# A change to a kernel

A Trainium2 kernel in Tile. Each change is traced through the code before it is run; then its result is given, and at the end why.

## The inputs

From the reference program:

~~~python
D_MODEL = 1024
BATCH = 1
SEQ = 1024
DEPTH = 1
CHUNK = 64
Q_BLOCK = 128
POOL_WIDTH = D_MODEL // 2
POOL_WINDOWS = (2, 4, 8, 16)
N_POOL_GROUPS = len(POOL_WINDOWS)
POOL_GROUP = POOL_WIDTH // N_POOL_GROUPS
SB_HEAD_DIM = 64
SB_HEADS = (D_MODEL // 2) // SB_HEAD_DIM
SB_WIDTH = SB_HEADS * SB_HEAD_DIM
IN_WIDTH = POOL_WIDTH + 3 * SB_WIDTH
N_BRANCHES = 2
D_FF = 4 * D_MODEL
RMS_EPS = 1e-6
kernel_name = "hybrid_pool_stickbreak_block"
_drawn_inputs = setup_inputs
def setup_inputs(seed: int = 0) -> dict:
    key = jax.random.key(seed)
    ks = jax.random.split(key, 20)
    f32 = jnp.float32
    nrm = lambda k, shape, fan_in: jax.random.normal(k, shape, f32) * (fan_in ** -0.5)
    gain = lambda k, n: 1.0 + 0.02 * jax.random.normal(k, (n,), f32)
    return {
        "x": jax.random.normal(ks[0], (BATCH, SEQ, D_MODEL), f32),
        "g_pre_mix": gain(ks[1], D_MODEL),
        "w_in": nrm(ks[2], (D_MODEL, IN_WIDTH), D_MODEL),
        "w_pool_mix": nrm(ks[3], (N_POOL_GROUPS, POOL_GROUP, POOL_GROUP), POOL_GROUP),
        "pool_scale": gain(ks[4], POOL_WIDTH),
        "w_br_pool": nrm(ks[5], (POOL_WIDTH, D_MODEL), POOL_WIDTH),
        "w_br_sb": nrm(ks[6], (SB_WIDTH, D_MODEL), SB_WIDTH),
        "w_gate": nrm(ks[7], (D_MODEL, N_BRANCHES * D_MODEL), D_MODEL),
        "b_gate": 0.01 * jax.random.normal(ks[8], (N_BRANCHES * D_MODEL,), f32),
        "w_out": nrm(ks[9], (D_MODEL, D_MODEL), D_MODEL),
        "g_post_mix": gain(ks[10], D_MODEL),
        "g_pre_mlp": gain(ks[11], D_MODEL),
        "w_up": nrm(ks[12], (D_MODEL, D_FF), D_MODEL),
        "w_down": nrm(ks[13], (D_FF, D_MODEL), D_FF),
        "g_post_mlp": gain(ks[14], D_MODEL),
    }
def setup_inputs(seed=0):
    import zlib
    import numpy as np
    out = dict(_drawn_inputs(seed))
    spreads = {}
    factors = {'g_pre_mix': 3.071,
     'pool_scale': 13.29,
     'b_gate': 23.428,
     'g_post_mix': 10.557,
     'g_pre_mlp': 37.414,
     'g_post_mlp': 60.537}
    for name, (base, spread) in spreads.items():
        noise = np.random.default_rng([zlib.crc32(name.encode()), seed]).standard_normal(out[name].shape)
        drawn = base * np.exp(spread * noise) if base else spread * noise
        out[name] = __import__('jax').numpy.asarray(drawn.astype(out[name].dtype))
    for name, factor in factors.items():
        out[name] = (out[name] * factor).astype(out[name].dtype)
    return out
~~~

## The kernel

This version passes the check below. Parts that the changes do not touch are left out, as marked.

~~~python
import concourse.bass as bass
import concourse.tile as tile
from concourse import mybir
F32 = mybir.dt.float32
F32R = mybir.dt.float32r
BF16 = mybir.dt.bfloat16
AF = mybir.ActivationFunctionType
ALU = mybir.AluOpType
PSUM = bass.MemoryType.PSUM
DRAM = bass.MemoryType.DRAM
VS = 33
LAG = 4
P = 128
H = 512
NK = 8
EPS = 1e-6
TABLES = "natural_log_exp_and_others"
N_U, N_QK, N_V, N_G, N_BR, N_OUT, N_UP, N_DN = 4, 8, 4, 16, 8, 8, 32, 32
O_U = 0
O_QK = O_U + N_U
O_V = O_QK + N_QK
O_G = O_V + N_V
O_BR = O_G + N_G
O_OUT = O_BR + N_BR
O_UP = O_OUT + N_OUT
O_DN = O_UP + N_UP
N_W = O_DN + N_DN
V_PRE_MIX, V_POST_MIX, V_PRE_MLP, V_POST_MLP, V_PSC, V_BG, N_VEC = 0, 8, 16, 24, 32, 36, 52
class Block:
    def __init__(self, tc, x, w, wmix, vec, eye, eyeb, maskb, rcnt, out):
        self.tc, self.nc = tc, tc.nc
        self.x, self.w, self.wmix, self.vec, self.out = x, w, wmix, vec, out
        self.consts = (eye, eyeb, maskb, rcnt)
        self.sched = []
        self.next_prep = 0
        self.prepped = {}
        self.side, self.side_at, self.steps = None, None, 0
        self.pin = False
        self.cut = 1024
        self.marks = []
    def prep(self, key, g, slot=None, pieces=(), load=None):
        nc = self.nc
        raw = self.wp.tile([P, 1024], F32, name="wraw", tag="wraw", bufs=2)
        if slot is None:
            hi = self.wp.tile([P, 1024], F32R, name="whi", tag="whi", bufs=3)
            lo = self.wp.tile([P, 1024], F32R, name="wlo", tag="wlo", bufs=3)
        else:
            if slot % 2 == 0:
                t = self.hp.tile([P, 4, 1024], F32R, name="stash", tag=f"h2_lo{slot // 2}")
                self.stash[slot] = t[:, 0, :], t[:, 1, :]
                self.stash[slot + 1] = t[:, 2, :], t[:, 3, :]
            hi, lo = self.stash[slot]
        edges = [0] + list(pieces) + [1024]
        for a, b in zip(edges, edges[1:]):
            c = slice(a, b)
            nc.sync.dma_start(raw[:, c], self.w[g][:, c])
            if load is not None:
                load()
            n = min(b - a, self.cut)
            for i in range(a, b, n):
                c = slice(i, i + n)
                nc.scalar.copy(hi[:, c], raw[:, c])
                nc.vector.tensor_sub(lo[:, c], raw[:, c], hi[:, c].bitcast(F32))
        self.prepped[key] = (hi, lo)
    def weights(self, key, ahead=1):
        i = self.order_at[key]
        while self.next_prep <= min(i + ahead, len(self.order) - 1):
            k, g = self.order[self.next_prep][:2]
            self.prep(k, g, *self.order[self.next_prep][2:])
            self.next_prep += 1
        return self.prepped[key]
    def set_order(self, order):
        self.order = order
        self.order_at = {o[0]: i for i, o in enumerate(order)}
        assert len(self.order_at) == len(order)
    def mm3(self, ps, terms, first=True, last=True):
        nc = self.nc
        n = len(terms)
        for i, (wh, wl, rh, rl) in enumerate(terms):
            if self.pin and len(self.marks) >= LAG:
                with self.tc.issue_after(self.marks[-LAG].ins):
                    nc.tensor.matmul(ps, wh, rh, start=first and i == 0, stop=False)
            else:
                nc.tensor.matmul(ps, wh, rh, start=first and i == 0, stop=False)
            nc.tensor.matmul(ps, wh, rl, start=False, stop=False)
            nc.tensor.matmul(ps, wl, rh, start=False, stop=last and i == n - 1)
    def dense_steps(self, ps, wt, rhs, c0=0, cn=H):
        wh, wl = wt
        rh, rl = rhs
        for k in range(NK):
            a, b, c = slice(k * P, k * P + P), slice(c0, c0 + cn), (k == 0, k == NK - 1)
            self.mm3(ps, [(wh[:, a], wl[:, a], rh[:, k, b], rl[:, k, b])], *c)
            self.tick()
            yield
    def dense(self, ps, wt, rhs, c0=0, cn=H):
        for _ in self.dense_steps(ps, wt, rhs, c0, cn):
            pass
    def beside(self, gen):
        self.side, self.steps = gen, 0
        self.side_at = next(gen, None)
    def tick(self):
        self.steps += 1
        while self.side_at is not None and self.steps >= self.side_at:
            self.side_at = next(self.side, None)
    def finish_side(self):
        while self.side_at is not None:
            self.side_at = next(self.side, None)
    def rstd(self, ms, pool, tmp, n=H, bufs=2, out=None):
        nc = self.nc
        y = out if out is not None else pool.tile([P, H], F32, name="ny", tag="ny", bufs=bufs)[:, :n]
        b = pool.tile([P, H], F32, name="nb", tag=tmp[0], bufs=tmp[1])[:, :n]
        if self.table_inst is not None:
            with self.tc.issue_after(self.table_inst):
                nc.scalar.activation(y, ms, AF.Ln, bias=self.eps)
        else:
            nc.scalar.activation(y, ms, AF.Ln, bias=self.eps)
        nc.scalar.activation(y, y, AF.Exp, scale=-0.5)
        nc.vector.scalar_tensor_tensor(out=b, in0=ms, scalar=EPS, in1=y, op0=ALU.add, op1=ALU.mult)
        nc.vector.tensor_mul(b, b, y)
        nc.vector.scalar_tensor_tensor(out=y, in0=b, scalar=-3.0, in1=y, op0=ALU.add, op1=ALU.mult)
        return y
    def split_gain(self, src, gain, r, hi, lo, pool):
        nc = self.nc
        n = src.shape[-1]
        f = pool.tile([P, H], F32, name="nf", tag="nf", bufs=4)[:, :n]
        nc.vector.scalar_tensor_tensor(out=f, in0=src, scalar=gain, in1=r, op0=ALU.mult, op1=ALU.mult)
        nc.scalar.copy(hi, f)
        nc.vector.tensor_sub(lo, f, hi.bitcast(F32))
    def build(self):
        tc, nc = self.tc, self.nc
        self.table_inst = None
        order = [(("u", g), O_U + g) for g in (0, 1, 2, 3)]
        order += [(("q", 0), O_QK), (("k", 0), O_QK + 1)]
        self.fill = {
            -1: [("g", 0)],
            0: [("g", 8), ("g", 1)],
# ... lines 137 to 144 left out
        }
        order += [(("v", 0, j), O_V + j) for j in range(2)]
        for h in range(-1, 9):
            for f in self.fill[h]:
                if f[0] == "v":
                    if f[1] == 0:
                        order += [(("v", 1, j), O_V + 2 + j) for j in range(2)]
                elif f[0] == "g":
                    if f[-1] != 1 or len(f) == 2:
                        order.append((f[:2], O_G + f[1]))
                else:
                    order.append((f, O_QK + 2 * f[1] + (f[0] == "k")))
        order += [(("br", e), O_BR + e) for e in range(8)]
        order += [(("out", 0, e), O_OUT + e) for e in range(8)]
        order += [(("out", 1, e), O_OUT + e) for e in (4, 3, 2, 1, 0)]
        for c in range(4):
            if c == 0:
                order += [(("up", c, f, 0), O_UP + f) for f in range(8)]
                order += [(("up", c, f, 1), O_UP + f) for f in (4, 3, 2, 1, 0)]
            else:
                order += [(("up", c, f), O_UP + 8 * c + f) for f in range(8)]
            if c == 3:
                order += [(("dn", c, e, 0), O_DN + 8 * c + e, e if e < 4 else None) for e in range(8)]
                order += [(("dn", c, 4, 1), O_DN + 8 * c + 4), (("dn", c, 5, 2), O_DN + 8 * c + 5)]
            else:
                order += [(("dn", c, e), O_DN + 8 * c + e) for e in range(8)]
        self.set_order(order)
        cp = tc.alloc_tile_pool(name="const", bufs=1, side="left")
        self.wp = tc.alloc_tile_pool(name="weights", bufs=1, side="left")
        self.big = tc.alloc_tile_pool(name="big", bufs=1, side="left")
        dp = tc.alloc_tile_pool(name="scratch", bufs=1, space=DRAM)
        self.gscr = [dp.tile([P, 1024], F32, name=f"gscr{i}") for i in range(16)]
        self.yscr = [[dp.tile([P, 1024], F32R, name=f"yscr{i}_{j}") for j in range(2)] for i in range(4)]
        self.stash = {}
        self.xscr = [[dp.tile([P, H], F32, name=f"xscr{h}_{e}") for e in range(8)] for h in range(2)]
        nc.scalar.preload_act_table_set(TABLES)
        self.ones = cp.tile([P, P], F32, name="ones")
        nc.vector.memset(self.ones, 1.0 / 1024.0)
        self.one1 = cp.tile([P, 1], F32, name="one1")
        nc.vector.memset(self.one1, 1.0)
        self.eps = cp.tile([P, 1], F32, name="eps")
        nc.vector.memset(self.eps, EPS)
        self.vt = cp.tile([P, N_VEC], F32, name="vt")
        nc.sync.dma_start(self.vt, self.vec)
        self.gn = cp.tile([P, 32], F32, name="gn")
        nc.vector.tensor_scalar(out=self.gn, in0=self.vt[:, 0:32], scalar1=-0.5, scalar2=None, op0=ALU.mult)
        self.eye = cp.tile([P, P], F32, name="eye")
        self.eyeb = cp.tile([P, P], BF16, name="eyeb")
        self.maskb = cp.tile([P, P], BF16, name="maskb")
        self.rcnt = cp.tile([P, 16], F32, name="rcnt")
        self.rp = tc.alloc_tile_pool(name="row", bufs=1, side="left")
        self.rb = [self.rp.tile([P, H], F32, name=f"rb{h}") for h in range(2)]
        self.rcol = cp.tile([P, NK], F32, name="rcol")
        edge = tc.alloc_tile_pool(name="edge", bufs=1, side="right")
        self.edge = edge.tile([P, 24], F32, name="edge")
        self.dps = tc.alloc_tile_pool(name="att_d", bufs=2, space=PSUM)
        self.zps = tc.alloc_tile_pool(name="att_z", bufs=1, space=PSUM)
# ... lines 202 to 204 left out
        self.phase_mlp()
        edge.release()
        for p in (self.rp, self.big, self.wp, cp, dp):
            p.release()
    def phase_in(self):
        tc, nc = self.tc, self.nc
        pa = tc.alloc_tile_pool(name="in_a", bufs=1, side="right")
        xs = [pa.tile([P, NK, H], F32, name=f"x{h}") for h in range(2)]
        def load(h, k, n):
            nc.sync.dma_start(xs[h][:, k : k + n, :], self.x[h][:, k : k + n, :])
        todo = [(0, 0, 1), (0, 1, 1), (0, 2, 2)]
        self.prep(*self.order[0], pieces=(256, 512), load=lambda: load(*todo.pop(0)))
        self.next_prep = 1
        self.weights(("u", 1), 0)
        load(0, 4, 2)
        load(0, 6, 2)
        self.weights(("u", 2), 0)
        for k in range(0, NK, 2):
            load(1, k, 2)
        for t, src in zip((self.eye, self.eyeb, self.maskb, self.rcnt), self.consts):
            nc.gpsimd.dma_start(t, src)
        self.hT = []
        accs = []
        for h in range(2):
            hi = self.big.tile([P, NK, H], F32R, name=f"hT_hi{h}", tag=f"big_hi{h}")
            lo = self.big.tile([P, NK, H], F32R, name=f"hT_lo{h}", tag=f"big_lo{h}")
            self.hT.append((hi, lo))
            acc = pa.tile([P, H], F32, name="acc", bufs=2)
            accs.append(acc)
# ... lines 234 to 240 left out
            for k in range(NK):
                sq = pa.tile([P, H], F32, name="sq", bufs=3) if k else acc
# ... lines 243 to 245 left out
        def stats(h):
            ms = self.zps.tile([P, H], F32, name="ms", tag="at" if h == 0 else "o", bufs=1)
            nc.tensor.matmul(ms, self.ones, accs[h], start=True, stop=True)
            self.rstd(ms, pa, ("sq", 3), out=self.rb[h])
            rt = self.zps.tile([P, H], F32, name="rt", tag="at", bufs=1)
            for j in range(4):
                nc.tensor.transpose(rt[:, j * P : j * P + P], self.rb[h][:, j * P : j * P + P], self.eye)
            nc.vector.tensor_copy(
                self.rcol[:, 4 * h : 4 * h + 4].rearrange("p (j o) -> p j o", o=1),
                rt.rearrange("p (j o) -> p j o", o=P)[:, :, 0:1],
            )
        z0 = self.zps.tile([P, 1024], F32, name="zu0", tag="z", bufs=2)
        z1 = self.zps.tile([P, 1024], F32, name="zu1", tag="z", bufs=2)
        d2 = [self.dps.tile([P, H], F32, name="du", tag="d") for _ in range(2)]
# ... lines 260 to 266 left out
        def stats_side():
            yield 2
            stats(0)
            yield 14
            stats(1)
# ... lines 272 to 278 left out
        pa.release()
        kw = dict(side="right", reuse_waits="tile")
        self.op = tc.alloc_tile_pool(name="oT", bufs=1, **kw)
        self.qp = tc.alloc_tile_pool(name="qk", bufs=1, **kw)
        self.vp = tc.alloc_tile_pool(name="v", bufs=1, **kw)
        pb = tc.alloc_tile_pool(name="in_b", bufs=1, **kw)
        self.sp = pb
        self.qk, self.v = {}, {}
        def u_out(g, ps):
            if g not in us:
                us[g] = self.op.tile([P, 1024], F32, name=f"u{g}", tag=f"oT{g}")
            for h, d in ps:
                nc.vector.tensor_mul(us[g][:, h * H : h * H + H], d, self.rb[h])
        wm = pb.tile([P, 4, P], F32, name="wm", tag="win", bufs=3)
        nc.gpsimd.dma_start(wm, self.wmix)
        wmh = pb.tile([P, 4, P], F32R, name="wmh")
        wml = pb.tile([P, 4, P], F32R, name="wml")
        nc.scalar.copy(wmh, wm)
        nc.vector.tensor_sub(wml, wm, wmh.bitcast(F32))
        def pool_group(g):
            u = us[g]
            cur = u
            for i in range(g + 1):
                sh = 1 << i
                nxt = pb.tile([P, 1024], F32, name="win", tag="win", bufs=3)
# ... lines 304 to 313 left out
        def pool_mix(g, cur):
            sc = self.vt[:, V_PSC + g : V_PSC + g + 1]
            yl = us[g]
            ph = pb.tile([P, 1024], F32R, name="ph")
            pq = pb.tile([P, 1024], F32R, name="pq")
            nc.scalar.copy(ph, cur)
            nc.vector.tensor_sub(pq, cur, ph.bitcast(F32))
            for h in range(2):
                c = slice(h * H, h * H + H)
                d = self.zps.tile([P, H], F32, name="dm", tag=("o", "at")[h], bufs=1)
# ... lines 324 to 333 left out
        for h in range(2):
            d = self.dps.tile([P, H], F32, name="du", tag="d")
# ... lines 336 to 350 left out
        pb.release()
    def run(self, gen):
        for _ in gen:
            pass
    def job_qk(self, kind, p, h):
        nc = self.nc
        d = self.dps.tile([P, H], F32, name="dqk", tag="d")
        if (kind, p) not in self.qk:
            self.qk[(kind, p)] = [
                self.qp.tile([P, 1024], F32R, name=f"{kind}{2 * p + i}", tag=kind, bufs=3) for i in range(2)
# ... lines 361 to 365 left out
        s = self.sp.tile([P, H], F32, name="qs", tag="gs", bufs=2)
# ... lines 367 to 371 left out
        if kind == "q" and h == 1:
            sw = []
            for i in range(2):
                s = self.qp.tile([P, 1024], F32R, name=f"qs{2 * p + i}", tag="qs", bufs=3)
# ... lines 376 to 379 left out
    def job_v(self, grp):
        nc = self.nc
        w = [self.weights(("v", grp, j), 1 - j) for j in range(2)]
        for t in (7, 6, 5, 4, 3, 2, 1, 0):
            d = self.dps.tile([P, H], F32, name="dv", tag="d")
# ... lines 385 to 394 left out
            v = self.vp.tile([P, 4, P], F32R, name=f"v{grp}_{t}", tag="v", bufs=12)
# ... lines 396 to 402 left out
    def job_gate(self, i, h):
        nc = self.nc
        d = self.dps.tile([P, H], F32, name="dg", tag="d")
        yield from self.dense_steps(d, self.weights(("g", i)), self.hT[h])
        s = self.sp.tile([P, H], F32, name="gs", tag="gs", bufs=2)
        nc.vector.tensor_mul(s, d, self.rb[h])
        nc.gpsimd.dma_start(self.gscr[i][:, h * H : h * H + H], s)
    def fillers(self, h):
        out = []
        for f in self.fill[h]:
            if f[0] == "v":
                if f[1] == 0:
                    self.vg = self.job_v(1)
                out.append([self.vg, f[2] - f[1], f[2] == 32])
            elif f[0] == "g":
                out += [[self.job_gate(f[1], hf), 8, True] for hf in f[2:] or range(2)]
            else:
                out += [[self.job_qk(f[0], f[1], hf), 8, True] for hf in range(2)]
        return out
    def att_scores(self, h, i):
# ... lines 423 to 426 left out
        z = self.zps.tile([P, 1024], F32, name="z", tag="z", bufs=2)
# ... lines 428 to 439 left out
        tl = self.tp.tile([P, 1024], F32, name="T", tag="T", bufs=4)
        t, zz = tl[:, :w], z[:, :w]
        nc.scalar.activation(t, zz, AF.Abs)
        nc.scalar.activation(t, t, AF.Exp, scale=-1.0)
# ... lines 444 to 450 left out
    def att_out(self, h, g, a):
        nc = self.nc
        o = self.zps.tile([P, 256], F32, name="o", tag="o", bufs=1)
        hd = (h % 4) * P
        for m in range(g + 1):
            diag = m == g
            at = self.zps.tile([P, H], F32, name="at", tag="at", bufs=1)
            hi = self.tp.tile([P, H], F32R, name="ahi", tag="ahi", bufs=2)
            lo = self.tp.tile([P, H], F32R, name="alo", tag="alo", bufs=2)
# ... lines 460 to 478 left out
        u = self.sp.tile([P, 256], F32, name="ou", tag="ou", bufs=1)
        nc.scalar.copy(u[64:128, :], o[64:128, :])
        nc.vector.tensor_add(self.oT[h // 2][b : b + 64, g * 256 : g * 256 + 256], o[0:64, :], u[64:128, :])
    def pump(self, share):
        self.credit += share
        while self.credit >= 1.0 and self.queue:
            self.credit -= 1.0
            self.advance()
        if not self.queue:
            self.credit = 0.0
    def advance(self):
        item = self.queue[0]
        next(item[0])
        item[1] -= 1
        if item[1] == 0:
            if item[2]:
                self.run(item[0])
            self.queue.pop(0)
    def phase_attention(self):
        tc, nc = self.tc, self.nc
        self.oT = [self.op.tile([P, 1024], F32, name=f"oT{p}", tag=f"oT{p}") for p in range(4)]
        kw = dict(side="right", reuse_waits="tile")
        self.tp = tc.alloc_tile_pool(name="att", bufs=1, **kw)
        self.sp = tc.alloc_tile_pool(name="att_s", bufs=1, **kw)
# ... lines 503 to 506 left out
        prev = None
# ... lines 508 to 536 left out
        for _ in range(8):
# ... lines 538 to 545 left out
        for i in range(8):
            t = self.qp.tile([P, 1024], F32R, name=f"y{'hl'[i % 2]}{i // 2}", tag=("q", "qs", "k")[i % 3], bufs=3)
            nc.gpsimd.dma_start(t.bitcast(F32), self.yscr[i // 2][i % 2].bitcast(F32))
            self.yy.append(t)
        self.first_pool = [self.dps.tile([P, H], F32, name="dbr", tag="d") for _ in range(2)]
# ... lines 551 to 554 left out
    def branch_mm(self, d, e, b, h, x):
        wh, wl = self.weights(("br", e))
        c = slice(h * H, h * H + H)
        terms = []
        for k in range(4):
            a = slice((4 * b + k) * P, (4 * b + k + 1) * P)
            terms.append((wh[:, a], wl[:, a], x[0][k][:, c], x[1][k][:, c]))
        self.mm3(d, terms)
    def bank(self):
        self.banks += 1
        pool, n = (self.dps, 2) if self.banks % 7 < 2 else (self.ps, 5)
        return pool.tile([P, H], F32, name="d", tag="d", bufs=n)
    def phase_post(self):
        tc, nc = self.tc, self.nc
        pp = tc.alloc_tile_pool(name="post", bufs=1, side="right", reuse_waits="tile")
        self.ps = tc.alloc_tile_pool(name="ps", bufs=5, space=PSUM, reuse_waits="tile")
        self.banks = 1
        oh, ol = [], []
        for p in range(4):
            oh.append(pp.tile([P, 1024], F32R, name=f"oh{p}"))
            ol.append(pp.tile([P, 1024], F32R, name=f"ol{p}"))
            nc.scalar.copy(oh[p], self.oT[p])
            nc.vector.tensor_sub(ol[p], self.oT[p], oh[p].bitcast(F32))
        mg = []
        for h in range(2):
            hi = self.big.tile([P, NK, H], F32R, name=f"mg_hi{h}", tag=f"big_hi{h}")
            lo = self.big.tile([P, NK, H], F32R, name=f"mg_lo{h}", tag=f"big_lo{h}")
            mg.append((hi, lo))
        self.after = self.last_exp
        xs = ((self.yy[0::2], self.yy[1::2]), (oh, ol))
        def products(e, b):
            ds = []
            for h in range(2):
                d = self.bank()
                self.branch_mm(d, e, b, h, xs[b])
                ds.append(d)
            return ds
        def gated(e, b, ds):
            i = 8 * b + e
            gt = pp.tile([P, 1024], F32, name="gate", tag="gate", bufs=3)
            nc.gpsimd.dma_start(gt, self.gscr[i])
            with tc.issue_after(self.after.ins):
                self.after = nc.scalar.activation(gt, gt, AF.Sigmoid, bias=self.vt[:, V_BG + i : V_BG + i + 1])
            out = []
            for h in range(2):
                t = pp.tile([P, H], F32, name="t", tag=f"t{b}", bufs=2)
                nc.vector.tensor_mul(t, gt[:, h * H : h * H + H], ds[h])
                out.append(t)
            return out
        def merge(e, p, q):
            for h in range(2):
                hi, lo = mg[h]
                nc.vector.tensor_add(p[h], p[h], q[h])
                nc.scalar.copy(hi[:, e, :], p[h])
                nc.vector.tensor_sub(lo[:, e, :], p[h], hi[:, e, :].bitcast(F32))
        nxt = self.first_pool
        for e in range(8):
            d0 = nxt
            if e == 0:
                nxt = products(1, 0)
            p = gated(e, 0, d0)
            d1 = products(e, 1)
            q = gated(e, 1, d1)
            merge(e, p, q)
            if 0 < e < 7:
                nxt = products(e + 1, 0)
        after = self.after
        with tc.issue_after(after.ins):
            self.table_inst = nc.scalar.preload_act_table_set(TABLES).ins
        pp.release()
        self.qp.release()
        self.op.release()
        self.hp = tc.alloc_tile_pool(name="h2", bufs=1, side="right", reuse_waits="tile")
        ch = tc.alloc_tile_pool(name="chain", bufs=1, side="right", reuse_waits="tile")
        self.h2 = []
        for h in range(2):
            mix = {}
            acc = ch.tile([P, H], F32, name="acc", bufs=1)
            def mix_out(e, d, first):
                m = ch.tile([P, H], F32, name="mix", tag="mix", bufs=11)
                nc.scalar.copy(m, d)
                sq = acc if first else ch.tile([P, H], F32, name="sq", tag="nf", bufs=4)
                nc.scalar.activation(sq, d, AF.Square)
                if not first:
                    nc.vector.tensor_add(acc, acc, sq)
                mix[e] = m
            order = range(8) if h == 0 else range(7, -1, -1)
            prev = None
            for e in order:
                d = self.bank()
                wt = self.weights(("out", 0 if e > 4 else h, e))
                for k, _ in enumerate(self.dense_steps(d, wt, mg[h])):
                    if k == 3 and prev is not None:
                        mix_out(*prev, not mix)
                prev = (e, d)
            mix_out(*prev, False)
            self.finish_side()
            hi = self.hp.tile([P, NK, H], F32R, name=f"h2_hi{h}", tag=f"h2_hi{h}")
            lo = self.hp.tile([P, NK, H], F32R, name=f"h2_lo{h}", tag=f"h2_lo{h}")
            self.h2.append((hi, lo))
            self.beside(self.chain(ch, h, mix, acc, hi, lo))
        self.ch = ch
    def chain(self, ch, h, mix, acc, hi, lo):
        nc = self.nc
        yield 3
        ms = self.ps.tile([P, H], F32, name="ms", tag="ms", bufs=1)
        nc.tensor.matmul(ms, self.ones, acc, start=True, stop=True)
        r = self.rstd(ms, ch, ("nf", 4), bufs=1)
        acc2 = ch.tile([P, H], F32, name="acc2", bufs=1)
        for e in range(8):
            yield 7 + 4 * e
            xr = ch.tile([P, H], F32, name="xr", bufs=2)
            nc.sync.dma_start(xr, self.x[h][:, e, :])
            m = mix[e]
            nc.vector.scalar_tensor_tensor(
                out=m, in0=m, scalar=self.gn[:, V_POST_MIX + e : V_POST_MIX + e + 1], in1=r,
                op0=ALU.mult, op1=ALU.mult,
            )
            nc.vector.tensor_add(m, m, xr)
            nc.gpsimd.dma_start(self.xscr[h][e], m)
            g = self.gn[:, V_PRE_MLP + e : V_PRE_MLP + e + 1]
            nc.scalar.activation(hi[:, e, :], m, AF.Copy, scale=g)
            nc.vector.scalar_tensor_tensor(
                out=lo[:, e, :], in0=m, scalar=g, in1=hi[:, e, :].bitcast(F32), op0=ALU.mult, op1=ALU.subtract
            )
            sq = ch.tile([P, H], F32, name="sq", tag="nf", bufs=4) if e else acc2
            nc.scalar.activation(sq, m, AF.Square)
            if e:
                nc.vector.tensor_add(acc2, acc2, sq)
        yield 44
        ms = self.ps.tile([P, H], F32, name="ms", tag="ms", bufs=1)
        nc.tensor.matmul(ms, self.ones, acc2, start=True, stop=True)
        self.rstd(ms, ch, ("nf", 4), out=self.rb[h])
    def phase_mlp(self):
        tc, nc = self.tc, self.nc
        mp = None
        def up(c, f, h, wt, aT):
            d = self.bank()
            self.dense(d, wt, self.h2[h])
            t = (
                mp.tile([P, H], F32, name="r", tag="r", bufs=3)
                if mp is not None
                else self.ch.tile([P, H], F32, name="r", tag="nf", bufs=4)
            )
            hi, lo = aT[h]
            nc.vector.scalar_tensor_tensor(out=t, in0=d, scalar=0.0, in1=self.rb[h], op0=ALU.min, op1=ALU.mult)
            nc.scalar.activation(hi[:, f, :], t, AF.Square)
            nc.vector.tensor_mul(t, t, t)
            nc.vector.tensor_sub(lo[:, f, :], t, hi[:, f, :].bitcast(F32))
        def down(c, e, h, wt, aT, c0=0, cn=H):
            d = self.bank()[:, :cn]
            self.dense(d, wt, aT[h], c0, cn)
            t = ff[h][e][:, c0 : c0 + cn]
            if c == 0:
                nc.scalar.copy(t, d)
            else:
                nc.vector.tensor_add(t, t, d)
        for c in range(4):
            aT = []
            for h in range(2):
                aT.append((
                    self.big.tile([P, NK, H], F32R, name=f"a_hi{h}", tag=f"big_hi{h}"),
                    self.big.tile([P, NK, H], F32R, name=f"a_lo{h}", tag=f"big_lo{h}"),
                ))
            if c == 0:
                for f in range(8):
                    up(c, f, 0, self.weights(("up", c, f, 0)), aT)
                self.finish_side()
                self.ch.release()
                mp = tc.alloc_tile_pool(name="mlp", bufs=1, side="right", reuse_waits="tile")
                ff = [[mp.tile([P, H], F32, name=f"ff{i}_{e}") for e in range(8)] for i in range(2)]
                for f in range(7, -1, -1):
                    up(c, f, 1, self.weights(("up", c, f, 0 if f > 4 else 1)), aT)
            else:
                for f in range(8):
                    wt = self.weights(("up", c, f))
                    for h in range(2):
                        up(c, f, h, wt, aT)
            if c < 3:
                for e in range(8):
                    wt = self.weights(("dn", c, e))
                    for h in range(2):
                        down(c, e, h, wt, aT)
                continue
            x1 = []
            for h in range(2):
                t = self.hp.tile([P, NK, H], F32, name=f"x1_{h}", tag=f"h2_hi{h}")
                for e in range(8):
                    nc.gpsimd.dma_start(t[:, e, :], self.xscr[h][e])
                x1.append(t)
            def norm(h, ms, c0, cn):
                c = slice(c0, c0 + cn)
                r = self.rb[h][:, c]
                self.rstd(ms, mp, ("r", 3), n=cn, out=r)
                yield 0
                for e in range(8):
                    t = ff[h][e][:, c]
                    nc.vector.scalar_tensor_tensor(
                        out=t, in0=t, scalar=self.gn[:, V_POST_MLP + e : V_POST_MLP + e + 1], in1=r,
                        op0=ALU.mult, op1=ALU.mult,
                    )
                    nc.vector.tensor_add(t, t, x1[h][:, e, c])
                    (nc.sync if c0 == 0 or e % 2 else nc.scalar).dma_start(self.out[h, e][:, c], t)
                    yield 0
            parts = ((0, 0, H, range(8)), (1, 0, 256, (5, 6, 7, 0, 1, 2, 3, 4)), (1, 256, 256, (6, 7, 4, 0, 1, 2, 3, 5)))
            for i, (h, c0, cn, order) in enumerate(parts):
                acc = mp.tile([P, H], F32, name="acc", bufs=1)[:, :cn]
                for j, e in enumerate(order):
                    key = ("dn", c, e, 1 if i and e == 4 else 2 if i == 2 and e == 5 else 0)
                    down(c, e, h, self.weights(key), aT, c0, cn)
                    sq = mp.tile([P, H], F32, name="sq", tag="r", bufs=3)[:, :cn] if j else acc
                    nc.scalar.activation(sq, ff[h][e][:, c0 : c0 + cn], AF.Square)
                    if 0 < j < 7:
                        nc.vector.tensor_add(acc, acc, sq)
                self.finish_side()
                ms = self.ps.tile([P, H], F32, name="ms", tag="ms", bufs=1)[:, :cn]
                def sums(ms=ms, acc=acc, sq=sq):
                    nc.tensor.matmul(ms, self.ones, acc, start=True, stop=False)
                    nc.tensor.matmul(ms, self.ones, sq, start=False, stop=True)
                gen = norm(h, ms, c0, cn)
                def paced(gen=gen, sums=sums):
                    at = 4
                    yield at
                    sums()
                    for _ in gen:
                        at += 6
                        yield at
                self.beside(paced())
            self.finish_side()
        mp.release()
        self.hp.release()
        self.ps.release()
        self.dps.release()
def _layout(inputs):
    import numpy as np
    import ml_dtypes
    a = {k: np.asarray(v) for k, v in inputs.items()}
    def tiles(w, n):
        k, e = w.shape
        return w.reshape(k // P, P, e // n, n).transpose(2, 1, 0, 3).reshape(e // n, P, -1)
    w_in = a["w_in"]
    q, k = tiles(w_in[:, 512:1024], P), tiles(w_in[:, 1024:1536], P)
    qk = np.stack([q, k], 1).reshape(8, P, 1024)
    v = tiles(w_in[:, 1536:2048], 256).reshape(2, P, 2, 1024).transpose(0, 2, 1, 3).reshape(4, P, 1024)
    br = np.concatenate([tiles(a["w_br_pool"], P), tiles(a["w_br_sb"], P)], 2)
    dn = np.concatenate([tiles(a["w_down"][c * 1024 : (c + 1) * 1024], P) for c in range(4)], 0)
    w = np.concatenate(
        [tiles(w_in[:, :512], P), qk, v, tiles(a["w_gate"], P), br, tiles(a["w_out"], P), tiles(a["w_up"], P), dn], 0
    )
    names = ("g_pre_mix", "g_post_mix", "g_pre_mlp", "g_post_mlp", "pool_scale", "b_gate")
    vec = np.concatenate([a[n].reshape(-1, P).T for n in names], 1)
    x = a["x"].reshape(2, H, NK, P).transpose(0, 3, 2, 1)
    eye = np.eye(P, dtype=np.float32)
    mask = np.triu(np.full((P, P), -1e30, np.float32))
    rcnt = np.broadcast_to((1.0 / np.arange(1, 17)).astype(np.float32), (P, 16))
    d = {
        "x": x, "w": w, "wmix": a["w_pool_mix"].transpose(1, 0, 2), "vec": vec, "eye": eye,
        "eyeb": eye.astype(ml_dtypes.bfloat16), "maskb": mask.astype(ml_dtypes.bfloat16), "rcnt": rcnt,
    }
    return {n: np.ascontiguousarray(t) for n, t in d.items()}
def kernel(**inputs):
    import concourse.bacc as bacc
# ... lines 817 to 819 left out
    args = {
        n: nc.dram_tensor(n, t.shape, mybir.dt.from_np(t.dtype), kind="ExternalInput").ap() for n, t in arrays.items()
    }
    args["out"] = nc.dram_tensor("out", (2, 8, P, H), F32, kind="ExternalOutput").ap()
    with tile.TileContext(nc, schedule_with_timeline_sim=True) as tc:
        Block(tc, **args).build()
    r = run_bass_kernel_spmd(nc, [arrays], core_ids=[0])
    return r.results[0]["out"].transpose(0, 3, 1, 2).reshape(1, 1024, 1024)
~~~

## The check

Each version is built for the chip and then run in the instruction-level simulator with its race detector on. The run must end, and the outputs must be finite and agree with the reference within bounds. A version can fail by a data race, a semaphore race, a deadlock, NaN or inf, wrong values, a read of memory that it has not written, or a refusal by the build. The simulator fills memory that was never written with NaN and refuses most reads of bytes that still belong to an earlier tile. Tile gives a tile its slot at its first write; tiles of one tag take their slots in the order in which the code first writes them, while other ready work may be reordered; a deadlock over slots is found when the kernel is built.

## Change 1, to the kernel above

~~~diff
--- before.py
+++ after.py
@@ -25,6 +25,7 @@
 O_UP = O_OUT + N_OUT
 O_DN = O_UP + N_UP
 N_W = O_DN + N_DN
+N_FILL = 12
 V_PRE_MIX, V_POST_MIX, V_PRE_MLP, V_POST_MLP, V_PSC, V_BG, N_VEC = 0, 8, 16, 24, 32, 36, 52
 class Block:
     def __init__(self, tc, x, w, wmix, vec, eye, eyeb, maskb, rcnt, out):
@@ -46,7 +47,7 @@
             lo = self.wp.tile([P, 1024], F32R, name="wlo", tag="wlo", bufs=3)
         else:
             if slot % 2 == 0:
-                t = self.hp.tile([P, 4, 1024], F32R, name="stash", tag=f"h2_lo{slot // 2}")
+                t = self.big.tile([P, 4, 1024], F32R, name="stash", tag=f"big_lo{slot // 2}")
                 self.stash[slot] = t[:, 0, :], t[:, 1, :]
                 self.stash[slot + 1] = t[:, 2, :], t[:, 3, :]
             hi, lo = self.stash[slot]
@@ -69,6 +70,9 @@
             self.prep(k, g, *self.order[self.next_prep][2:])
             self.next_prep += 1
         return self.prepped[key]
+    @staticmethod
+    def pair(i):
+        return 8 * (i // 4) + i % 4, 8 * (i // 4) + 4 + i % 4
     def set_order(self, order):
         self.order = order
         self.order_at = {o[0]: i for i, o in enumerate(order)}
@@ -157,12 +161,8 @@
         order += [(("br", e), O_BR + e) for e in range(8)]
         order += [(("out", 0, e), O_OUT + e) for e in range(8)]
         order += [(("out", 1, e), O_OUT + e) for e in (4, 3, 2, 1, 0)]
+        order += [(("up", i), O_UP + self.pair(i)[0]) for i in range(N_FILL)]
         for c in range(4):
-            if c == 0:
-                order += [(("up", c, f, 0), O_UP + f) for f in range(8)]
-                order += [(("up", c, f, 1), O_UP + f) for f in (4, 3, 2, 1, 0)]
-            else:
-                order += [(("up", c, f), O_UP + 8 * c + f) for f in range(8)]
             if c == 3:
                 order += [(("dn", c, e, 0), O_DN + 8 * c + e, e if e < 4 else None) for e in range(8)]
                 order += [(("dn", c, 4, 1), O_DN + 8 * c + 4), (("dn", c, 5, 2), O_DN + 8 * c + 5)]
@@ -176,6 +176,8 @@
         self.gscr = [dp.tile([P, 1024], F32, name=f"gscr{i}") for i in range(16)]
         self.yscr = [[dp.tile([P, 1024], F32R, name=f"yscr{i}_{j}") for j in range(2)] for i in range(4)]
         self.stash = {}
+        self.pscr = [dp.tile([P, H], F32, name=f"pscr{i}") for i in range(N_FILL)]
+        self.ascr = [[dp.tile([P, H], F32, name=f"ascr{f}_{h}") for h in range(2)] for f in range(32)]
         self.xscr = [[dp.tile([P, H], F32, name=f"xscr{h}_{e}") for e in range(8)] for h in range(2)]
         nc.scalar.preload_act_table_set(TABLES)
         self.ones = cp.tile([P, P], F32, name="ones")
@@ -626,18 +628,19 @@
         self.op.release()
         self.hp = tc.alloc_tile_pool(name="h2", bufs=1, side="right", reuse_waits="tile")
         ch = tc.alloc_tile_pool(name="chain", bufs=1, side="right", reuse_waits="tile")
-        self.h2 = []
+        self.ch = ch
+        self.op7 = {}
+        self.xb = []
         for h in range(2):
-            mix = {}
+            mix = [ch.tile([P, 4, H], F32, name=f"mix{h}_{i}") for i in range(2)]
+            self.xb.append(mix)
             acc = ch.tile([P, H], F32, name="acc", bufs=1)
             def mix_out(e, d, first):
-                m = ch.tile([P, H], F32, name="mix", tag="mix", bufs=11)
-                nc.scalar.copy(m, d)
+                nc.scalar.copy(mix[e // 4][:, e % 4, :], d)
                 sq = acc if first else ch.tile([P, H], F32, name="sq", tag="nf", bufs=4)
                 nc.scalar.activation(sq, d, AF.Square)
                 if not first:
                     nc.vector.tensor_add(acc, acc, sq)
-                mix[e] = m
             order = range(8) if h == 0 else range(7, -1, -1)
             prev = None
             for e in order:
@@ -645,16 +648,20 @@
                 wt = self.weights(("out", 0 if e > 4 else h, e))
                 for k, _ in enumerate(self.dense_steps(d, wt, mg[h])):
                     if k == 3 and prev is not None:
-                        mix_out(*prev, not mix)
+                        mix_out(*prev, prev[0] == order[0])
                 prev = (e, d)
             mix_out(*prev, False)
             self.finish_side()
-            hi = self.hp.tile([P, NK, H], F32R, name=f"h2_hi{h}", tag=f"h2_hi{h}")
-            lo = self.hp.tile([P, NK, H], F32R, name=f"h2_lo{h}", tag=f"h2_lo{h}")
-            self.h2.append((hi, lo))
-            self.beside(self.chain(ch, h, mix, acc, hi, lo))
-        self.ch = ch
-    def chain(self, ch, h, mix, acc, hi, lo):
+            self.beside(self.chain(ch, h, mix, acc))
+    def operand(self, name, src, t=None, at=0):
+        nc = self.nc
+        if t is None:
+            t = [self.hp.tile([P, 4, H], F32R, name=f"{name}_{n}") for n in ("hi", "lo")]
+        hi, lo = (x[:, at : at + 4, :] for x in t)
+        nc.scalar.copy(hi, src)
+        nc.vector.tensor_sub(lo, src, hi.bitcast(F32))
+        self.op7[name] = hi, lo
+    def chain(self, ch, h, mix, acc):
         nc = self.nc
         yield 3
         ms = self.ps.tile([P, H], F32, name="ms", tag="ms", bufs=1)
@@ -665,18 +672,13 @@
             yield 7 + 4 * e
             xr = ch.tile([P, H], F32, name="xr", bufs=2)
             nc.sync.dma_start(xr, self.x[h][:, e, :])
-            m = mix[e]
+            m = mix[e // 4][:, e % 4, :]
             nc.vector.scalar_tensor_tensor(
                 out=m, in0=m, scalar=self.gn[:, V_POST_MIX + e : V_POST_MIX + e + 1], in1=r,
                 op0=ALU.mult, op1=ALU.mult,
             )
             nc.vector.tensor_add(m, m, xr)
             nc.gpsimd.dma_start(self.xscr[h][e], m)
-            g = self.gn[:, V_PRE_MLP + e : V_PRE_MLP + e + 1]
-            nc.scalar.activation(hi[:, e, :], m, AF.Copy, scale=g)
-            nc.vector.scalar_tensor_tensor(
-                out=lo[:, e, :], in0=m, scalar=g, in1=hi[:, e, :].bitcast(F32), op0=ALU.mult, op1=ALU.subtract
-            )
             sq = ch.tile([P, H], F32, name="sq", tag="nf", bufs=4) if e else acc2
             nc.scalar.activation(sq, m, AF.Square)
             if e:
@@ -685,22 +687,136 @@
         ms = self.ps.tile([P, H], F32, name="ms", tag="ms", bufs=1)
         nc.tensor.matmul(ms, self.ones, acc2, start=True, stop=True)
         self.rstd(ms, ch, ("nf", 4), out=self.rb[h])
+        for e in range(8):
+            m = mix[e // 4][:, e % 4, :]
+            nc.vector.scalar_tensor_tensor(
+                out=m, in0=m, scalar=self.gn[:, V_PRE_MLP + e : V_PRE_MLP + e + 1], in1=self.rb[h],
+                op0=ALU.mult, op1=ALU.mult,
+            )
+        if h == 0:
+            t = [self.big.tile([P, NK, H], F32R, name=f"b1_{n}", tag=f"big_{n}0") for n in ("hi", "lo")]
+            self.operand("b11", mix[0], t, 0)
+            self.operand("b21", mix[1], t, 4)
+            return
+        (b11, b21), (b12, b22) = self.xb
+        t = [self.big.tile([P, NK, H], F32R, name=f"b2_{n}", tag=f"big_{n}1") for n in ("hi", "lo")]
+        self.operand("b22", b22, t, 0)
+        nc.vector.tensor_sub(b11, b11, b12)
+        nc.vector.tensor_sub(b12, b12, b22)
+        nc.vector.tensor_add(b22, b22, b11)
+        nc.vector.tensor_sub(b21, b21, b22)
+        self.operand("t2", b22)
+        self.operand("t3", b12)
+        self.operand("t1", b11, t, 4)
+        self.operand("t4", b21)
+    def half(self, ps, wt, at, name):
+        wh, wl = wt
+        oh, ol = self.op7[name]
+        for k in range(4):
+            a = slice(at + k * P, at + k * P + P)
+            self.mm3(ps, [(wh[:, a], wl[:, a], oh[:, k, :], ol[:, k, :])], k == 0, k == 3)
+            self.tick()
+    def pair_weights(self, i):
+        nc = self.nc
+        raw = []
+        for f in self.pair(i):
+            t = self.wp.tile([P, 1024], F32, name="wraw", tag="wraw", bufs=2)
+            nc.sync.dma_start(t, self.w[O_UP + f])
+            raw.append(t)
+        a1, a2 = raw
+        a11, a12, a21, a22 = a1[:, :512], a1[:, 512:], a2[:, :512], a2[:, 512:]
+        def split(src, pool, tag, bufs):
+            n = src.shape[-1]
+            hi = pool.tile([P, 1024], F32R, name=f"{tag}hi", tag=f"{tag}hi", bufs=bufs)[:, :n]
+            lo = pool.tile([P, 1024], F32R, name=f"{tag}lo", tag=f"{tag}lo", bufs=bufs)[:, :n]
+            nc.scalar.copy(hi, src)
+            nc.vector.tensor_sub(lo, src, hi.bitcast(F32))
+            return hi, lo
+        w = {}
+        if i >= N_FILL:
+            w["a1"] = split(a1, self.wp, "w", 3)
+        sa = self.mp.tile([P, 1024], F32, name="sums", tag="sums", bufs=2)
+        sb = self.mp.tile([P, 1024], F32, name="sums", tag="sums", bufs=2)
+        s3, s1, s2, s4 = sa[:, :512], sa[:, 512:], sb[:, :512], sb[:, 512:]
+        nc.vector.tensor_add(s1, a21, a22)
+        nc.vector.tensor_add(s2, a11, s1)
+        nc.vector.tensor_add(s4, a12, s2)
+        w["sb"] = split(sb, self.mp, "s", 3)
+        nc.vector.tensor_add(s3, a11, a21)
+        w["sa"] = split(sa, self.mp, "s", 3)
+        w["a22"] = split(a22, self.wp, "w", 3)
+        return w
     def phase_mlp(self):
         tc, nc = self.tc, self.nc
-        mp = None
-        def up(c, f, h, wt, aT):
-            d = self.bank()
-            self.dense(d, wt, self.h2[h])
-            t = (
-                mp.tile([P, H], F32, name="r", tag="r", bufs=3)
-                if mp is not None
-                else self.ch.tile([P, H], F32, name="r", tag="nf", bufs=4)
-            )
-            hi, lo = aT[h]
-            nc.vector.scalar_tensor_tensor(out=t, in0=d, scalar=0.0, in1=self.rb[h], op0=ALU.min, op1=ALU.mult)
-            nc.scalar.activation(hi[:, f, :], t, AF.Square)
-            nc.vector.tensor_mul(t, t, t)
-            nc.vector.tensor_sub(lo[:, f, :], t, hi[:, f, :].bitcast(F32))
+        def act_out(f, h, t, src):
+            nc.scalar.activation(t, src, AF.Relu)
+            nc.scalar.activation(t, t, AF.Square)
+            nc.sync.dma_start(self.ascr[f][h], t)
+        for i in range(N_FILL):
+            wt = self.weights(("up", i), 1 if i < N_FILL - 1 else 0)
+            d, d2 = self.bank(), self.bank()
+            self.half(d, wt, 0, "b11")
+            t = self.ch.tile([P, H], F32, name="p1", tag="p1", bufs=3)
+            nc.scalar.copy(t, d)
+            nc.sync.dma_start(self.pscr[i], t)
+            self.half(d2, wt, 512, "b21")
+            c11 = self.ch.tile([P, H], F32, name="c11", tag="p1", bufs=3)
+            nc.vector.tensor_add(c11, t, d2)
+            act_out(self.pair(i)[0], 0, c11, c11)
+        self.finish_side()
+        self.ch.release()
+        self.mp = mp = tc.alloc_tile_pool(name="up", bufs=1, side="right", reuse_waits="tile")
+        seq = list(range(N_FILL, 16)) + list(range(N_FILL))
+        nxt = self.pair_weights(seq[0])
+        for n, i in enumerate(seq):
+            w = nxt
+            if n + 1 < 16:
+                nxt = self.pair_weights(seq[n + 1])
+            f1, f2 = self.pair(i)
+            def buf(name):
+                return mp.tile([P, H], F32, name=name, tag="a", bufs=10)
+            def product(wt, at, name):
+                d = self.bank()
+                self.half(d, wt, at, name)
+                return d
+            p1, u, v = buf("p1"), buf("u"), buf("v")
+            if i >= N_FILL:
+                nc.scalar.copy(p1, product(w["a1"], 0, "b11"))
+            else:
+                nc.sync.dma_start(p1, self.pscr[i])
+            nc.vector.tensor_sub(u, p1, product(w["sb"], 0, "t2"))
+            nc.vector.tensor_sub(v, product(w["sa"], 0, "t3"), u)
+            if i >= N_FILL:
+                nc.vector.tensor_add(p1, p1, product(w["a1"], 512, "b21"))
+                act_out(f1, 0, p1, p1)
+            d = product(w["sa"], 512, "t1")
+            c22 = buf("c22")
+            nc.vector.tensor_sub(c22, v, d)
+            nc.vector.tensor_add(u, u, d)
+            act_out(f2, 1, c22, c22)
+            nc.vector.tensor_add(v, v, product(w["a22"], 0, "t4"))
+            act_out(f2, 0, v, v)
+            nc.vector.tensor_add(u, u, product(w["sb"], 512, "b22"))
+            act_out(f1, 1, u, u)
+        mp.release()
+        self.hp.release()
+        mp = tc.alloc_tile_pool(name="mlp", bufs=1, side="right", reuse_waits="tile")
+        ff = [[mp.tile([P, H], F32, name=f"ff{i}_{e}") for e in range(8)] for i in range(2)]
+        def load(c):
+            pool, tag = (self.big, "big") if c % 2 == 0 else (mp, "odd")
+            aT = [
+                tuple(pool.tile([P, NK, H], F32R, name=f"a_{n}{h}", tag=f"{tag}_{n}{h}") for n in ("hi", "lo"))
+                for h in range(2)
+            ]
+            def fill():
+                for i in range(16):
+                    h, f = i // 8, i % 8
+                    t = mp.tile([P, H], F32, name="ar", tag="r", bufs=3)
+                    nc.sync.dma_start(t, self.ascr[8 * c + f][h])
+                    nc.scalar.copy(aT[h][0][:, f, :], t)
+                    nc.vector.tensor_sub(aT[h][1][:, f, :], t, aT[h][0][:, f, :].bitcast(F32))
+                    yield 4 + 7 * i
+            return aT, fill()
         def down(c, e, h, wt, aT, c0=0, cn=H):
             d = self.bank()[:, :cn]
             self.dense(d, wt, aT[h], c0, cn)
@@ -709,36 +825,22 @@
                 nc.scalar.copy(t, d)
             else:
                 nc.vector.tensor_add(t, t, d)
+        aT, fill = load(0)
+        self.run(fill)
         for c in range(4):
-            aT = []
-            for h in range(2):
-                aT.append((
-                    self.big.tile([P, NK, H], F32R, name=f"a_hi{h}", tag=f"big_hi{h}"),
-                    self.big.tile([P, NK, H], F32R, name=f"a_lo{h}", tag=f"big_lo{h}"),
-                ))
-            if c == 0:
-                for f in range(8):
-                    up(c, f, 0, self.weights(("up", c, f, 0)), aT)
-                self.finish_side()
-                self.ch.release()
-                mp = tc.alloc_tile_pool(name="mlp", bufs=1, side="right", reuse_waits="tile")
-                ff = [[mp.tile([P, H], F32, name=f"ff{i}_{e}") for e in range(8)] for i in range(2)]
-                for f in range(7, -1, -1):
-                    up(c, f, 1, self.weights(("up", c, f, 0 if f > 4 else 1)), aT)
-            else:
-                for f in range(8):
-                    wt = self.weights(("up", c, f))
-                    for h in range(2):
-                        up(c, f, h, wt, aT)
             if c < 3:
+                nxt, fill = load(c + 1)
+                self.beside(fill)
                 for e in range(8):
                     wt = self.weights(("dn", c, e))
                     for h in range(2):
                         down(c, e, h, wt, aT)
+                self.finish_side()
+                aT = nxt
                 continue
             x1 = []
             for h in range(2):
-                t = self.hp.tile([P, NK, H], F32, name=f"x1_{h}", tag=f"h2_hi{h}")
+                t = self.big.tile([P, NK, H], F32, name=f"x1_{h}", tag=f"big_hi{h}")
                 for e in range(8):
                     nc.gpsimd.dma_start(t[:, e, :], self.xscr[h][e])
                 x1.append(t)
@@ -782,7 +884,6 @@
                 self.beside(paced())
             self.finish_side()
         mp.release()
-        self.hp.release()
         self.ps.release()
         self.dps.release()
 def _layout(inputs):
~~~

### Trace

1. The diff, in order.
   - `N_FILL = 12`. The stash moves from `h2_lo*` to `big_lo0/1`. `pair` is added.
   - The weight order has 12 `("up", i)` keys in place of the up keys.
   - DRAM gains `pscr` (12) and `ascr` (32x2).
   - `phase_post` makes four `[P,4,H]` `mix` tiles. `h2` goes.
   - `operand` adds F32R pairs in `big` or `hp`. `chain` scales `mix` in place and forms `b11`..`t4`.
   - `half` and `pair_weights` use tags `wraw`, `whi/wlo`, `sums`, `shi/slo`.
   - `phase_mlp` has fill, a 16-pair loop, then `load(c)` into `big` or `odd`. `x1` moves to `big_hi*`.

2. Does the seven-product formula give the right blocks? `a11, a12` are k tiles 0..3 and 4..7 of `f1`; `a21, a22` are those of `f2`. B blocks are `xb[h][k half]`.
   - In-place edits: `b11 <- b11-b12`; `b12 <- b12-b22`; `b22 <- b22+b11`, that is B22+B11-B12 (`t2`); `b21 <- b21-b22`, that is B21-t2 (`t4`). `operand("b22", ...)` reads the old `b22` before it changes.
   - Sums: s1=a21+a22, s2=a11+s1, s4=a12+s2, s3=a11+a21.
   - This is the Winograd form with A's second row negated: S1=-s1, S2=-s2, S3=s3, S4=s4, T1=-t1, T2=t2, T3=-t3, T4=-t4.
   - u=P1-s2·t2 is U2. v=s3·t3-u is -U3. d=s1·t1 is P5. c22=v-d is -U7, the true C22, since that row was negated.
   - v+a22·t4 is -(U3-P4), the true C21. u+d+s4·B22 is C12. p1+a12·B21 is C11.
   - Operand columns: `sa` at 0 is s3, at 512 s1; `sb` at 0 is s2, at 512 s4; `a22` was split alone, so 0. All agree.

3. Sign of the activation. `rstd` ends with `(b-3)*y`, with b near 1, so it gives -2·rstd; `gn` is -0.5·gain. The new chain multiplies `m` by both: +gain·rstd·m. Relu then Square replaces the old `min(d,0)*rb`, squared. Relu is in every table set by the Trainium skill's page "ScalarE: Activation LUTs", so no switch can make it wrong.

4. Are all activations stored? `pair(0)=(0,4)`, `pair(11)=(19,23)`, `pair(12)=(24,28)`, `pair(15)=(27,31)`: 32 rows once each. Fill stores `(f1,0)` for i<12; the loop stores `(f1,0)` for i>=12 and the other three for every i. So 64 `ascr` tiles are written before `load` reads them. `pscr[0..11]` are written in fill before `dma_start(p1, ...)`.

5. Do `b11` and `b21` exist when fill starts? The h=0 chain runs beside the h=1 out products: 8x8=64 ticks, last yield 44, then the splits; `finish_side` closes anything left. Both names are set before fill. `b1_*` takes `big_*0`; `mg[0]` is last read by the h=0 products, earlier in the code. `b2_*` takes `big_*1` in the h=1 chain, after `mg[1]`'s last read. Fill gives 96 ticks, so that chain ends inside it, and `finish_side` precedes `ch.release()`.

6. In-place scaling against the store `dma_start(self.xscr[h][e], m)`: the residual must be saved unscaled. The DMA read is traced before the scaling write, and Tile orders that write after the read. Both parties touch the same tile, so this WAR is seen.

7. Can the lookahead in `pair_weights` lock up? `whi` has 3 slots. Pair 12 writes a1, a22; pair 13 a1 (third), then a22 (fourth), traced before pair 12's products. The fourth needs a1(12) freed, hence `product(w["a1"], 512, "b21")`, traced later.
   - That product needs a1(12), `op7` and a bank. The banks before it drain through p1, u and v, which need pair 12's `sa`, `sb`. None needs anything from pair 13.
   - `shi`: sb12, sa12, sb13, then sa13 waits for sa12, last read by pair 12's `t1` product. Again nothing of pair 13.
   - `sums` (2): first written sa, sb, sa, sb. sb(14) waits for the split of sa13, which waits as above; pair 14's splits are not needed by pair 12 or 13.
   - `wraw` (2): pair 14's second load waits for a22(13)'s split, the same chain.
   - Blocked writes can be passed by other ready work, so every wait ends in an earlier pair. No cycle. Tag `a` holds 10 for 4 per pair, freed by pair.

8. Stash early write. `weights(("dn",2,7))` with ahead 1 prepares `("dn",3,0)` into `big_lo0`, where `a_lo0` of chunk 2 is still to be read by `down(2,7,...)`. The stash write waits; those products need weights prepared earlier and `aT`, not the stash. Slot 2 likewise takes `big_lo1`. Chunk 3's activations live in `odd`, so stash and `x1` (`big_hi*`) overwrite nothing live.

9. `load` pacing: 16 steps to yield 109, against 128 ticks per chunk. c=0 to 1 fills `odd`, 1 to 2 fills `big` after chunk 0's reads, 2 to 3 fills `odd` after chunk 1's. `run(fill)` completes chunk 0 first.

10. Space, right side.
   - Post phase before: h2 64, mix 22, nf 8, xr 4, acc 2, acc2 2, ny 2 = 104 KiB. After: six hp tiles of 8 = 48, mix 32, p1 6, the same 18 = 104 KiB.
   - Up pool: sums 8, shi/slo 24, a 20 = 52, plus hp 48 = 100 KiB.
   - Mlp: ff 32, r 6, acc 2, odd 64 = 104, equal to the old 64+40.
   - A stash tile is 4·1024·4 = 16384 bytes, equal to NK·H·4. PSUM remains 2+5+1 banks.

11. Operand legality. Every new VectorE op has at most one PSUM input (`v` reads one product and SBUF `u`). `half` writes [P,512] fp32, one bank, with `start` at k=0 and `stop` at k=3. No GpSimd compute or DMA touches PSUM. Only 512 columns of an `a22` pair are written, and only those are read.

12. Rounding: operands keep hi and lo parts and three products, so the extra additions cost a few fp32 units, far short of a wrong sign or block. Left-out lines set `pin` and marks; not guessed at.

13. Weighing: no certain fault emerged. The riskiest new access is the fourth `whi` write traced ahead of its slot's last reader; it closes because `product(w["a1"], 512, "b21")` depends on nothing from the next pair. The remaining doubt is a slot refusal by the build, then tolerance. The forecast is that it passes.

Verdict before the run: it passes the check (chance of passing: 82 in 100).

### Result

The version passed the check. It also gave the right result on a Trainium2 chip.

## Why change 1 passed

A near version was refused by the build:

~~~text
ValueError: Not enough space for pool "chain" with 58 kb per partition, max_allocated=0 in MemoryType.SB. There was 57.75 kb per partition left
  Pool allocated at kernel.py:630
  line 926, in kernel: Block(tc, **args).build()
  line 210, in build: p.release()
~~~

From that version to this one:

~~~diff
--- before.py
+++ after.py
@@ -757,9 +757,9 @@
             d, d2 = self.bank(), self.bank()
             self.half(d, wt, 0, "b11")
-            t = self.ch.tile([P, H], F32, name="p1", tag="p1", bufs=4)
+            t = self.ch.tile([P, H], F32, name="p1", tag="p1", bufs=3)
             nc.scalar.copy(t, d)
             nc.sync.dma_start(self.pscr[i], t)
             self.half(d2, wt, 512, "b21")
-            c11 = self.ch.tile([P, H], F32, name="c11", tag="p1", bufs=4)
+            c11 = self.ch.tile([P, H], F32, name="c11", tag="p1", bufs=3)
             nc.vector.tensor_add(c11, t, d2)
             act_out(self.pair(i)[0], 0, c11, c11)
~~~

The place that the message shows to be tight is the right side of SBUF while `chain` and `h2` are both live; the later `mlp` pool, 104 KiB alone, is as large as the two together. Counted per partition, `chain` holds four `mix` tiles (32 KiB), `nf` 8, `xr` 4, `acc` 2, `acc2` 2, `ny` 2 and the new `p1` tag. With `bufs=3`, `p1` is 6 KiB, so `chain` is 56 KiB. The near version had `bufs=4`, hence 8 KiB and 58 KiB, exactly the "58 kb" of its message, against "57.75 kb per partition left". So `t = self.ch.tile([P, H], F32, name="p1", tag="p1", bufs=3)` and the matching `c11` line keep it inside, with 1.75 KiB to spare.

`h2` holds six `[P, 4, H]` tiles, 48 KiB. 48 + 56 = 104 KiB, the same as the earlier kernel's 64 + 40.

The message, together with the tile sizes in the code, gives the rule: a pool must fit in what the live pools leave.

The values hold because the in-place updates of `b11`, `b12`, `b22` and `b21` form the operands of a seven-product block multiplication, and the loop's subtractions match their signs.

The trace in hindsight. Step 10 decided the risk that the near run exposes: its 56 KiB for `chain` and 48 KiB for `h2` recount correctly, as do the 52 KiB up pool and the later 104 KiB. The last step ranked the `whi` lookahead first, while the near run shows that space had only 1.75 KiB to spare; its remaining doubt was "a slot refusal by the build", which does not name the space of a pool. Step 12 rested its rounding claim on an estimate and noted left-out lines that set `pin` and marks. The pass settles rounding within the bounds, the slot waits of steps 7 and 8, and the space; the chip run also gave the right result.

To carry over. When a change adds a tag to a pool that is live beside another nearly full one, add the bytes of every tag times its `bufs` at that moment, since one 2 KiB buffer can decide the build. For a rewritten block product, work the signs through the in-place updates by hand.
